# A change to a kernel

A Trainium2 kernel in raw Bass. Each change is traced through the code before it is run; then its result is given, and at the end why.

## The inputs

From the reference program:

~~~python
D_MODEL = 1024
BATCH = 1
SEQ = 1024
DEPTH = 2
CHUNK = 64
Q_BLOCK = 128
RMS_EPS = 1e-6
ROPE_BASE = 10000.0
RET_HEADS = 8
RET_QK_DIM = D_MODEL // RET_HEADS
RET_V_DIM = 2 * RET_QK_DIM
RET_QK_WIDTH = RET_HEADS * RET_QK_DIM
RET_WIDTH = RET_HEADS * RET_V_DIM
RET_IN = 2 * RET_QK_WIDTH + 2 * RET_WIDTH
MLA_HEADS = 8
MLA_NOPE = 128
MLA_ROPE = 64
MLA_V = 128
MLA_WIDTH = MLA_HEADS * MLA_V
Q_LORA = 384
KV_LORA = 256
MLA_IN = Q_LORA + MLA_WIDTH
DEPTH_2 = 1
N_MIXERS = 2
D_FF = 4 * D_MODEL
EPS = 1e-6
GLA_HEADS = 4
GLA_DK = D_MODEL // 2
GLA_DV = D_MODEL
GLA_HEAD_K = GLA_DK // GLA_HEADS
GLA_HEAD_V = GLA_DV // GLA_HEADS
GLA_GATE_RANK = 16
GLA_GATE_NORM = 16.0
GLA_CHUNK = 64
GLA_IN = 2 * GLA_DK + 2 * GLA_DV + GLA_GATE_RANK
FOX_HEADS = 16
FOX_HEAD_DIM = D_MODEL // FOX_HEADS
FOX_BLOCK = 128
FOX_IN = 3 * D_MODEL + FOX_HEADS + D_MODEL
_drawn_inputs = setup_inputs
def setup_inputs(seed=0):
    out = dict(first_inputs(seed))
    for name, value in second_inputs(seed + 1).items():
        if name != "x":
            out[name + "_2"] = value
    return out
def setup_inputs(seed=0):
    import zlib
    import numpy as np
    out = dict(_drawn_inputs(seed))
    spreads = {}
    factors = {'g_kv': 3.085,
     'g_kv_lat': 2.745,
     'g_pre_b': 2.803,
     'g_q_lat': 4.146,
     'g_post_b': 4.077,
     'l0_b_gk_2': 3.667,
     'l0_g_onorm_2': 9.0,
     'l0_norm_ffn_2': 3.868}
    for name, (base, spread) in spreads.items():
        noise = np.random.default_rng([zlib.crc32(name.encode()), seed]).standard_normal(out[name].shape)
        drawn = base * np.exp(spread * noise) if base else spread * noise
        out[name] = __import__('jax').numpy.asarray(drawn.astype(out[name].dtype))
    for name, factor in factors.items():
        out[name] = (out[name] * factor).astype(out[name].dtype)
    return out
~~~

## The kernel

This version passes the check below. Parts that the changes do not touch are left out, as marked.

~~~python
import math
import collections
import functools
import itertools
from contextlib import ExitStack
import concourse.bass as bass
import numpy as np
from concourse import mybir
F32 = mybir.dt.float32
F32R = mybir.dt.float32r
BF16 = mybir.dt.bfloat16
U32 = mybir.dt.uint32
# ... lines 13 to 17 left out
SEQ = 1024
DM = 1024
NT = SEQ // P
KT = DM // P
HALF = 512
# ... lines 23 to 28 left out
MLA_HEADS = 8
NOPE, MROPE, MV = 128, 64, 128
Q_LORA, KV_LORA = 384, 256
GLA_HEADS = 4
GK = 128
# ... lines 34 to 36 left out
GLA_HALF = 64
# ... lines 38 to 43 left out
        half = width // 2
# ... lines 45 to 93 left out
def retention_and_latents(nc, block, held, place, x, x_cols, gain_in, w_wide, w_narrow, gated, w, gain, g_post, x_next, g_kv, g_pre, w_lat, w_gate, g_lat,
# ... lines 95 to 100 left out
    with ExitStack() as ctx:
        def bank(name):
            return ctx.enter_context(nc.psum_tensor(name, [P, HALF], F32))
        sems = []
        def sem(name):
            sems.append(held.enter_context(nc.semaphore(name)))
            return sems[-1]
# ... lines 108 to 148 left out
        def cols(t):
            src = staging if t < 2 else late_cols
# ... lines 151 to 161 left out
        KW = RET_W // P
# ... lines 163 to 167 left out
        ROW_AT = [80, 88] + [8 * i for i in range(8)] + [96, 136, 144, 152, 104, 168]
        wh = [place(f"wa_wh{kt}", [P, DM], F32R, KB * ROW_AT[kt]) for kt in range(KW)]
        wl = [place(f"wa_wl{kt}", [P, DM], F32R, KB * ROW_AT[kt] + 4 * KB) for kt in range(KW)]
# ... lines 171 to 264 left out
        def row_upper(act, kt):
            src, arrived, count = row_place(kt)
            act.wait_ge(arrived, count)
            act.activation(wh[kt][:, :], src, ACT.Copy, scale=gain[:, kt % n_gain:kt % n_gain + 1]).then_inc(wh_done, 1)
        def row_lower(dve, kt):
            dve.wait_ge(wh_done, kt + 1)
            dve.scalar_tensor_tensor(wl[kt][:, :], row_place(kt)[0], gain[:, kt % n_gain:kt % n_gain + 1],
                                     wh[kt][:, :].bitcast(F32), ALU.mult, ALU.subtract).then_inc(wl_done, 1)
# ... lines 273 to 289 left out
        def _(sp):
# ... lines 291 to 354 left out
            for dst, name in ((rcos, "cos_ret"), (rsin, "sin_ret"), (xi, "ret_xi"), (zeta, "ret_zeta"), (carry, "ret_carry")):
                sp.dma_start(dst[:], con[name]).then_inc(con_in, 16)
            load_decay(0, 0)
            load_decay(1, 1)
            def load_row(kt):
                dst, arrived, _ = row_place(kt)
                sp.dma_start(dst, w[kt * P:(kt + 1) * P, :]).then_inc(arrived, 16)
# ... lines 362 to 387 left out
            for t in range(NT):
# ... lines 389 to 392 left out
                if t in (4, 5):
                    dst = (gin, gin1)[t - 4]
# ... lines 395 to 414 left out
        def _(sp):
# ... lines 416 to 427 left out
            def load_row(kt):
                sp.wait_ge(wl_done, {9: 6, 10: 7, 11: 8, 12: 9, 13: 10, 14: 11, 15: 12}[kt])
                dst, arrived, _ = row_place(kt)
                sp.dma_start(dst, w[kt * P:(kt + 1) * P, :]).then_inc(arrived, 16)
# ... lines 432 to 959 left out
        def _(dve):
            def g_lower(t, slot):
                for q in range(NQ):
                    dve.wait_ge(gh_done, t * NQ + q + 1)
                    dve.tensor_tensor(gl[:, slot, 4 * q:4 * q + 4, :], g_ps[q][:, :].rearrange("p (k n) -> p k n", k=4),
                                      gh[:, slot, 4 * q:4 * q + 4, :].bitcast(F32), ALU.subtract).then_inc(gl_done, 1)
# ... lines 966 to 1018 left out
            with dve.Fori(2, NT // 2) as pair:
                for u in range(2):
                    finish(2 * pair + u - 2, u, pair - 1)
                    g_lower(2 * pair + u, u)
# ... lines 1023 to 1043 left out
        def _(pe):
            def project(out, t, weights, at, rows, first_at=None):
                hi, lo = weights
                for kt in rows:
                    if first_at is not None:
# ... lines 1049 to 1060 left out
            def three(out, high, low, start, stop):
                (ah, bh), (al, bl) = high, low
                pe.matmul(out, al, bh, start=start, stop=False)
                pe.matmul(out, ah, bl, start=False, stop=False)
                return pe.matmul(out, ah, bh, start=False, stop=stop)
            def attend(s, h, t, older):
# ... lines 1067 to 1070 left out
                last = three(o_ps[:, 0:RV], (sTh[:, :], vh[:, t % 2, :]), (sTl[:, :], vl[:, t % 2, :]), True, t == 0)
                if t:
                    pe.wait_ge(qTl_done, s + 1)
                    pe.wait_ge(R_done, states(h, t))
                    last = three(o_ps[:, 0:RV], (qTh[:, t % 2, :], Rh[:, :]), (qTl[:, t % 2, :], Rl[:, :]), False, True)
                if t < NT - 1:
                    pe.wait_ge(kzl_done, states(h, t) + 1)
                    last = three(k_ps[:, 0:RV], (kzh[:, t % 2, :], vh[:, t % 2, :]), (kzl[:, t % 2, :], vl[:, t % 2, :]), True, True)
                last.then_inc(attend_mm, 1)
            def scores(s):
                pe.wait_ge(qkT_copied, s + 1)
                if type(s) is not int or s > 0:
                    pe.wait_ge(sT_part, s)
                pe.matmul(s_ps[:, 0:P], qkT[:, 1, :], qkT[:, 0, :], start=True, stop=True).then_inc(s_mm, 1)
            def step(s, h, t, weights, older, pair=None, between=lambda: None, middle=lambda: None):
# ... lines 1086 to 1098 left out
                if pair is not None:
# ... lines 1100 to 1270 left out
Latents = collections.namedtuple("Latents", "ll_done pieces Tl_done split unit_mm unit_done units gate_out stored")
Attended = collections.namedtuple("Attended", "last j_mm s_mm exp_done v_mm g_done g_out qrT_mm cleared")
def attention(place, sems, banks, kv, cq, spare, gains, w_head, silu_gate, con, ident, staging, gated, la, retired):
    kvh, kvl = kv
    cqh, cql = cq
    SCALE = (NOPE + MROPE) ** -0.5
# ... lines 1277 to 1285 left out
    def sem(name):
        return sems("at_" + name)
    raw = sb(high, "raw", [P, 5, P])
    wh = sb(high, "wh", [P, 5, P], F32R)
    wl = sb(high, "wl", [P, 5, P], F32R)
# ... lines 1291 to 1297 left out
    qrT = sb(low, "qrT", [P, MLA_HEADS // 2, SEQ])
    twice = sb(upper, "twice", [P, SEQ])
    cos = sb(high, "cos", [P, NT, MROPE // 2])
    sin = sb(high, "sin", [P, NT, MROPE // 2])
    RW = MLA_HEADS * MROPE
# ... lines 1303 to 1305 left out
    vh, vl = (w[:, 4:8, :].rearrange("p (u a) (b n) -> p u (a b) n", u=2, n=P) for w in spare)
    prob = sb(upper, "prob", [P, 2, SEQ])
    sg = sb(upper, "sg", [P, 2, SEQ])
    early = sb(upper, "early", [P, P], BF16, 2)
    late = sb(upper, "late", [P, P // 2], BF16, 2)
    nmax = sb(upper, "nmax", [P, 2])
    rsum = sb(upper, "rsum", [P, 2])
    rinv = sb(upper, "rinv", [P, 2])
    s_ps, T_ps, j_ps, v_ps = banks
    rope_in, w_in, raw_gained, cleared = sem("rope_in"), sem("w_in"), sem("raw_gained"), sem("cleared")
    sg_in = [sem("sg_in0"), sem("sg_in1")]
    g_out = [sem("g_out0"), sem("g_out1")]
    (all_v_mm, v_copied, r_mm, qr_done, rot_part, qrT_mm, qrT_copied, twice_in, early_set) = (
        sem(n) for n in "all_v_mm v_copied r_mm qr_done rot_part qrT_mm qrT_copied twice_in early_set".split())
    (mask_done, wh_done, wl_done, vh_done, vl_done, rh_done, rl_done, j_mm, jh_done, jl_done, s_mm, max_done,
     exp_done, inv_done, prob_done, T_mm, Th_done, Tl_done, v_mm, g_done) = (
        sem(n) for n in ("mask_done wh_done wl_done vh_done vl_done rh_done rl_done j_mm jh_done jl_done s_mm max_done "
                         "exp_done inv_done prob_done T_mm Th_done Tl_done v_mm g_done").split())
# ... lines 1324 to 1331 left out
        return (h, i - n) if i >= n else (h - 1, i - n + NT)
    def projection(g):
        return ((2, 3, 4), (0, 1))[g // 2], ((cqh, cql), (kvh, kvl))[g // 2], g % 2
    FIRST = (0, 2, 1, 3)
    def last_head(h):
# ... lines 1337 to 1348 stand in the diff
            head(2 * pair + 1, 1, False, 2)
            head(2 * pair + 2, 0, False, 2)
        head(H - 3, 1, False, 2)
        head(H - 2, 0, False, 1)
        head(H - 1, 1, False, 0)
    def sync(sp, meanwhile):
# ... lines 1355 to 1359 left out
        def load_weights(h):
            sp.wait_ge(wl_done, 2 * h)
            sp.dma_start(raw[:], w_head[ds(h, 1), :, :, :].rearrange("a p k n -> p (a k) n")).then_inc(w_in, 16)
        def load_rotary(h, u):
            if type(h) is not int or h:
                sp.wait_ge(rl_done, 2 * h)
            for half in range(2):
                sp.dma_start(twice[half * MROPE:(half + 1) * MROPE, :],
                             qrT[u * MROPE:(u + 1) * MROPE, ds(h // 2, 1), :].rearrange("p a n -> p (a n)"))\
                  .then_inc(twice_in, 16)
        def head(h, u, first, behind):
            if behind:
                load_rotary(h + 1, 1 - u)
            if behind > 1:
                load_weights(h + 2)
            if not behind:
                meanwhile(sp, True)
            if not first:
                store(h - 1, 1 - u)
                if behind:
                    sp.wait_ge(g_out[1 - u], 8 * (h + 1 - (1 - u)))
            if behind:
                load_gate(h + 1, 1 - u)
            else:
                meanwhile(sp, False)
        sp.wait_ge(la.ll_done, la.pieces)
        sp.dma_start(cos[:], con["cos_mla"]).then_inc(rope_in, 16)
        sp.dma_start(sin[:], con["sin_mla"]).then_inc(rope_in, 16)
# ... lines 1388 to 1395 stand in the diff
            if part == 0:
                act.wait_ge(w_in, 16 * h + 16)
            if not first:
                act.wait_ge(j_mm, 3 + part if type(h) is int and h == 1 else 4 * h - 2 + 2 * part)
            for k in ((2, 3, 4), (0, 1))[part]:
                last = act.activation(wh[:, k, :], raw[:, k, :], ACT.Copy, scale=gains[:, k:k + 1])
            last.then_inc(wh_done, 1)
        def v_upper(h, slot):
# ... lines 1404 to 1416 stand in the diff
                act.wait_ge(T_mm, TG * h + g + 1)
                if g == groups(i)[0][0] and (i > 1 or type(h) is not int or h):
                    act.wait_ge(v_mm, 4 * h + i // 2)
                act.activation(pth[:, k0:k0 + nk, i % 2 * P:(i % 2 + 1) * P],
                               T_ps[g % 2][:, 0:nk * P].rearrange("p (k n) -> p k n", n=P), ACT.Copy).then_inc(Th_done, 1)
# ... lines 1422 to 1428 left out
        def head(h, u, first, behind):
            for i in range(NT):
# ... lines 1431 to 1435 left out
                if first and i == 0:
                    project_upper(0, 0, 3, True)
                    w_upper(1, 1)
                hh, g = projection_at(h, i, behind)
                if i == 1 and projected(i, behind):
                    project_upper(hh, 1 - u if behind else u, g)
                if i % 2:
                    transposed_upper(h, i - 1)
                if i != 1 and projected(i, behind):
                    project_upper(hh, 1 - u if behind else u, g)
                if i == 0:
                    r_upper(h, 1)
                if not behind:
# ... lines 1449 to 1452 left out
                if i in (2, 4) and behind > 1:
                    w_upper(h + 2, i // 2 - 1)
                if i == 5:
                    r_upper(h + 1, 0)
        def r_copy(t):
# ... lines 1458 to 1460 left out
            act.activation(qr[:, t % 2, :], (j_ps, v_ps)[t % 2][:, :], ACT.Copy, scale=SCALE).then_inc(qr_done, 1)
# ... lines 1462 to 1466 left out
        w_upper(0, 0, True)
        w_upper(0, 1, True)
        for t in range(NT):
# ... lines 1470 to 1474 left out
            act.activation(qrT[:, :, t * P:(t + 1) * P], T_ps[t % 2][:, :].rearrange("p (a n) -> p a n", a=4),
                           ACT.Copy).then_inc(qrT_copied, 1)
# ... lines 1477 to 1482 left out
        w_upper(1, 0)
# ... lines 1484 to 1486 left out
    def w_lower(dve, h, part):
        dve.wait_ge(wh_done, 2 * h + part + 1)
        for k in ((2, 3, 4), (0, 1))[part]:
            last = dve.scalar_tensor_tensor(wl[:, k, :], raw[:, k, :], gains[:, k:k + 1],
                                            wh[:, k, :].bitcast(F32), ALU.mult, ALU.subtract)
        last.then_inc(wl_done, 1)
    def w_lower_apart(pool, h, part):
        at = slice(*((2, 5), (0, 2))[part])
        n = at.stop - at.start
        pool.wait_ge(wh_done, 2 * h + part + 1)
        pool.tensor_tensor(raw[:, at, :], raw[:, at, :], gains[:, at].unsqueeze(2).broadcast_to([P, n, P]), ALU.mult)\
            .then_inc(raw_gained, 1)
        pool.wait_ge(raw_gained, 2 * h + part - 2)
        pool.tensor_tensor(wl[:, at, :], raw[:, at, :], wh[:, at, :].bitcast(F32), ALU.subtract).then_inc(wl_done, 1)
# ... lines 1501 to 1504 left out
    def r_lower(eng, h, half):
        at = slice(half * HALF, (half + 1) * HALF)
        eng.wait_ge(rh_done, 2 * h + half + 1)
        eng.tensor_tensor(rl[:, at], twice[:, at], rh[:, at].bitcast(F32), ALU.subtract).then_inc(rl_done, 1)
    def gpsimd(pool):
# ... lines 1510 to 1515 left out
        pool.wait_ge(rope_in, 32)
        W = MROPE // 2
# ... lines 1518 to 1536 left out
        pool.sem_clear(retired).then_inc(cleared, 1)
        def head(h, u, first, behind):
# ... lines 1539 to 1541 left out
            if behind:
                v_lower(pool, h + 1, 1 - u)
            for part in range(2):
                if behind > 1:
                    w_lower_apart(pool, h + 2, part)
            if behind:
                r_lower(pool, h + 1, 0)
        v_lower(pool, 0, 0)
        pool.wait_ge(wl_done, 3)
        w_lower_apart(pool, 1, 1)
        heads(pool, head)
# ... lines 1553 to 1559 stand in the diff
            else:
                dve.tensor_tensor(kl[:, u, at], bank[:, :], kh[:, u, at].bitcast(F32), ALU.subtract).then_inc(jl_done, 1)
        def maximum(h, i):
            dve.wait_ge(s_mm, NT * h + i + 1)
            w = (i + 1) * P
            dve.tensor_reduce(nmax[:, i % 2:i % 2 + 1], s_ps[i % 2][:, :, :].rearrange("p a n -> p (a n)")[:, 0:w],
                              AX_X, ALU.max, negate=True).then_inc(max_done, 1)
        def transposed_lower(h, i):
            for g, k0, nk in groups(i):
                dve.wait_ge(Th_done, TG * h + g + 1)
                at = (slice(None), slice(k0, k0 + nk), slice(i % 2 * P, (i % 2 + 1) * P))
# ... lines 1571 to 1580 left out
        def gate(h, j, slot):
# ... lines 1582 to 1584 left out
            at = slice(2 * j * P, (2 * j + 2) * P)
            dve.tensor_tensor(sg[:, slot, at], v_ps[:, 0:2 * P], sg[:, slot, at], ALU.mult).then_inc(g_done, 1)
        def head(h, u, first, behind):
            for i in range(NT):
                maximum(h, i)
                if not behind and i % 2:
# ... lines 1591 to 1598 left out
                hh, g = projection_at(h, i, behind)
                if i == 1 and projected(i, behind):
                    project_lower(hh, 1 - u if behind else u, g)
# ... lines 1602 to 1607 left out
                if i != 1 and projected(i, behind):
                    project_lower(hh, 1 - u if behind else u, g)
                if not behind and i % 2 == 0:
                    meanwhile(dve, i)
        w_lower(dve, 0, 0)
        w_lower(dve, 0, 1)
# ... lines 1614 to 1617 left out
        w_lower(dve, 1, 0)
# ... lines 1619 to 1623 left out
    def tensor(pe, meanwhile):
        def three(out, pairs, start, stop):
            (ah, al), (bh, bl) = pairs
            pe.matmul(out, al, bh, start=start, stop=False)
            pe.matmul(out, ah, bl, start=False, stop=False)
            return pe.matmul(out, ah, bh, start=False, stop=stop)
        def project(h, g, first=False):
            if g % 2 == 0:
                pe.wait_ge(wl_done, 2 * h + g // 2 + 1)
            ks, (sh, sl), half = projection(g)
# ... lines 1634 to 1644 stand in the diff
            if older >= 2:
                pe.wait_ge(exp_done, NT * h + i - 1)
            opening = type(h) is int and h == 0
            if i == 0:
                pe.wait_ge(jl_done, 4 * h + 2 if opening or last_head(h) else 4 * h + 4)
            if (opening or last_head(h)) and i == 4:
                pe.wait_ge(jl_done, 4 * h + 4)
            if i % 4 == 0:
                pe.wait_ge(rl_done, 2 * h + i // 4 + 1)
            q = slice(i * P, (i + 1) * P)
            for c in range(i // 4 + 1):
                n = min(HALF, (i + 1) * P - c * HALF)
                ks = slice(c * HALF, c * HALF + n)
                out = s_ps[i % 2][:, c, 0:n]
                three(out, ((qh[:, u, q], ql[:, u, q]), (kh[:, u, ks], kl[:, u, ks])), True, False)
# ... lines 1660 to 1673 left out
        def values(h, j, slot):
# ... lines 1675 to 1679 left out
            for k in range(2 * j + 2):
                a = P if k == 2 * j + 1 else 0
                last = three(v_ps[:, a:2 * P], ((vh[:, slot, k, :], vl[:, slot, k, :]), (pth[:, k, a:], ptl[:, k, a:])),
                             k == 0, k == 2 * j + 1)
            last.then_inc(v_mm, 1)
        def head(h, u, first, behind):
            for i in range(NT):
# ... lines 1687 to 1689 left out
                hh, g = projection_at(h, i, behind)
                if i == 0 and projected(i, behind):
# ... lines 1692 to 1694 left out
                if i == 1 and projected(i, behind):
# ... lines 1696 to 1702 left out
                if i > 1 and projected(i, behind):
                    project(hh, g)
        def rotary(t):
            if t >= 2:
                pe.wait_ge(qr_done, t - 1)
            for k in range(3):
                last = three((j_ps, v_ps)[t % 2][:, :],
# ... lines 1710 to 1712 left out
        pe.wait_ge(la.Tl_done, la.split)
# ... lines 1714 to 1717 left out
        for t in range(NT):
            if t >= 2:
                pe.wait_ge(v_copied, t - 1)
            for n in range(2):
                for k in range(2):
                    last = three(s_ps[t % 2][:, n, :],
# ... lines 1724 to 1729 left out
            if t >= 2:
                pe.wait_ge(qrT_copied, t - 1)
# ... lines 1732 to 1735 left out
        for g in FIRST[:3]:
# ... lines 1737 to 1739 left out
        pe.wait_ge(qrT_copied, NT)
# ... lines 1741 to 1745 left out
    return (Attended(sg[:, (H - 1) % 2, :], j_mm, s_mm, exp_done, v_mm, g_done, g_out, qrT_mm, cleared),
# ... lines 1747 to 1750 left out
    at = 0
# ... lines 1752 to 1758 left out
def gla_columns(w_in):
    w = w_in.reshape(KT, P, -1)
# ... lines 1761 to 1767 left out
Opening = collections.namedtuple("Opening", "meanwhile programs split wl_done y_mm y_done xl_done x_out attended")
Closing = collections.namedtuple("Closing", "meanwhile programs split wl_done gT_mm gl_done y_mm y_done xl_done xn_done x_out")
def gla_heads(place, sems, banks, xT, gain, w_qk, w_vr, w_low, w_up, b_gk, masks, which, ident, neghalf, staging, arrived, gated, wb):
# ... lines 1771 to 1778 left out
    BT = NT // 2
# ... lines 1780 to 1819 left out
    j_ps, vr_ps, l_ps, T_ps, o_ps, k_ps = banks
    def sem(name):
        return sems("gl_" + name)
# ... lines 1823 to 1825 left out
    (ones_set, low_w_high, low_w_done, low_mm, low_high_done, low_done, up_high_done, up_done, wh_done, wl_done, z_mm, mn_done, d_done, e_done, ln_done, la_done, b_done, sub_done, exp_done,
     mul_done, qk_mm, qk_copied, vr_mm, silu_done, score_mm, part_done, mask_done, attend_mm, R_done,
     o_copied, sq_done, mo_done, ro_done, G_done) = (sem(n) for n in (
        "ones_set low_w_high low_w_done low_mm low_high_done low_done up_high_done up_done wh_done wl_done z_mm mn_done d_done e_done ln_done la_done b_done sub_done exp_done "
        "mul_done qk_mm qk_copied vr_mm silu_done score_mm part_done mask_done attend_mm R_done "
        "o_copied sq_done mo_done ro_done G_done").split())
# ... lines 1832 to 1836 left out
    def gates_of(h, half):
        if half is None:
            return slice(0, SEQ), h + 2
        return slice(half * HALF, (half + 1) * HALF), half + 1
    def queries(c, level):
        at = level * BT * QUERIES
        return lv_main[c][:, at:at + BT * QUERIES].rearrange("p (t n) -> p t n", t=BT)
    def keys(c, level):
        at = NL * BT * QUERIES + (level - 1) * HALF
# ... lines 1846 to 1848 left out
    def own_chunk(src, t):
        if t >= NT - 4:
            return own_qk[src is k][t // 2 - 2][:, t % 2, :]
        return src[:, t * P:(t + 1) * P]
# ... lines 1853 to 1855 left out
    def behind_reference(src, level, r):
        n = GLA_BLOCKS[level]
        return src.rearrange("p (t g x) -> p t g x", t=BT, x=4 * n)[:, :, :, (r + 1) * n:]
    def gate_bank(half, first):
        return vr_ps[half][:, :] if first else j_ps[:, half, :]
# ... lines 1861 to 1869 left out
    def sync(sp, meanwhile):
        def load_piece(h, i):
            sp.wait_ge(wl_done, PIECES * h + i - 1)
            _, _, rows, _ = piece_rows(i)
            src = w_qk if i < 2 else w_vr
            sp.dma_start(raw[:, i % 2, :], src[ds(h, 1), :, rows[0]:rows[-1] + 1, :].rearrange("a p k n -> p (a k n)"))\
# ... lines 1876 to 1902 left out
    def sync_early(sp, t):
        if t == 0:
            for dst, src in ((up_raw, w_up[:, 0:GK]), (bias, b_gk), (mask, masks), (parts, which)):
                sp.dma_start(dst[:], src).then_inc(con_in, 16)
# ... lines 1907 to 1917 left out
    def up_upper(act, h):
        if type(h) is int and h == 0:
# ... lines 1920 to 1937 left out
    def scalar(act, meanwhile):
        def w_upper(h, i):
            piece_upper(act, h, i)
# ... lines 1941 to 1944 left out
        def log_gates(h, half=None):
# ... lines 1946 to 1958 left out
        def qk_copy(h, g):
            act.wait_ge(qk_mm, 4 * h + g + 1)
            dst, scale = ((q, GK ** -0.5), (k, 1.0))[g % 2]
# ... lines 1962 to 2008 left out
        for half in range(2):
# ... lines 2010 to 2069 left out
    def vector(dve, meanwhile):
        def w_lower(h, i):
            piece_lower(dve, h, i)
# ... lines 2073 to 2088 left out
        def sum_gates(h, half=None):
# ... lines 2090 to 2097 left out
        def exponents(h, c, older):
            dve.wait_ge(b_done, c + 1 if type(h) is int and h == 0 else h + 2)
# ... lines 2100 to 2102 left out
            for level, n in enumerate(GLA_BLOCKS):
                if level:
                    src = b[:, at].rearrange("p (g n) -> p g n", n=n)
                    dve.tensor_tensor(keys(c, level).rearrange("p (g n) -> p g n", n=n),
                                      src[:, :, n - 1:n].broadcast_to([P, HALF // n, n]), src, ALU.subtract)
                for r in range(3):
                    src = b[:, at].rearrange("p (t g x) -> p t g x", t=BT, x=4 * n)
# ... lines 2110 to 2113 left out
            src = b[:, at].rearrange("p (t u n) -> p t u n", u=2, n=n)
            dst = halves(c).rearrange("p (t u n) -> p t u n", u=2, n=n)
# ... lines 2116 to 2118 left out
            src = b[:, at].rearrange("p (t n) -> p t n", n=P)
            dve.tensor_tensor(lv_rest[c][:, 1, :].rearrange("p (t n) -> p t n", n=P),
                              src[:, :, P - 1:P].broadcast_to([P, BT, P]), src, ALU.subtract).then_inc(sub_done, 1)
        def products(h, c):
# ... lines 2123 to 2125 left out
            for level in range(NL):
                if level:
                    dve.tensor_tensor(keys(c, level), keys(c, level), k[:, at], ALU.mult)
                for r in range(3):
                    dst = by_reference(c, level, r)
                    dve.tensor_tensor(dst, dst, behind_reference(q[:, at], level, r), ALU.mult)
            dst = halves(c).rearrange("p (t u n) -> p t u n", u=2, n=GLA_HALF)
# ... lines 2133 to 2155 left out
        def gather_weights(s, older):
# ... lines 2157 to 2165 left out
            for level, n in enumerate(GLA_BLOCKS):
                bank, groups = (l_ps, l_ps, T_ps)[level], P // (4 * n)
                for r in range(3):
# ... lines 2169 to 2171 left out
                    dve.copy_predicated(
                        aT_parts[i % 2][:, :].rearrange("p (g x) -> p g x", x=4 * n)[:, :, (r + 1) * n:],
                        mask[:, w:w + groups].unsqueeze(2).broadcast_to([P, groups, x]),
                        bank[:, at:at + groups * x].rearrange("p (g x) -> p g x", x=x)).then_inc(part_done, 1)
# ... lines 2176 to 2185 left out
        def head(h, older, more):
            for t in range(NT):
                step(h * NT + t, h, t, older)
                if more and t < 2:
                    w_lower(h + 1, t)
# ... lines 2191 to 2203 left out
            if more:
                w_lower(h + 1, 2)
                w_lower(h + 1, 3)
                exponents(h + 1, 0, 1)
                w_lower(h + 1, 4)
                w_lower(h + 1, 5)
# ... lines 2210 to 2212 left out
        wb.split[1](dve)
        dve.wait_ge(ones_set, 1)
        split_gates(0, 0)
        for half in range(2):
            wb.split[2](dve, half=half)
        sum_gates(0, 0)
        w_lower(0, 2)
        w_lower(0, 3)
# ... lines 2221 to 2224 left out
        w_lower(0, 4)
        w_lower(0, 5)
# ... lines 2227 to 2237 left out
    def tensor(pe, meanwhile):
        def transposed_product(out, wh_, wl_, cols, half):
            at = slice(half * HALF, (half + 1) * HALF)
# ... lines 2241 to 2245 left out
        def project_low(half):
            at = slice(half * HALF, (half + 1) * HALF)
# ... lines 2248 to 2255 left out
        def gates(h, only=None):
            if only is None:
# ... lines 2258 to 2260 left out
            for half in (range(2) if only is None else (only,)):
                last = pe.matmul(gate_bank(half, only is not None), up[:, :], low[:, half * HALF:(half + 1) * HALF],
                                 start=True, stop=True)
            last.then_inc(z_mm, 1)
        def project_qk(h, g):
            if type(h) is not int or h:
# ... lines 2267 to 2269 left out
            transposed_product(j_ps[:, g % 2, :], qkh, qkl, slice(g % 2 * GK, (g % 2 + 1) * GK), g // 2).then_inc(qk_mm, 1)
# ... lines 2271 to 2282 left out
        def attend(s, t, older):
            c, at = t // BT, slice(t % BT * P, (t % BT + 1) * P)
# ... lines 2285 to 2292 left out
        def scores(s, h, t, older):
            c, at = t // BT, slice(t % BT * P, (t % BT + 1) * P)
# ... lines 2295 to 2332 left out
        for half in range(2):
            wb.split[3](pe, half=half)
# ... lines 2335 to 2348 left out
def attention_closing(place, sems, banks, xT, w, x, g_post, ident, neghalf, staging, arrived, x_next, gated, at):
    KB = 1024
    KW = w.shape[0] // P
    xh, xl = xT
    y_ps, x_ps = banks
    WH_AT, WL_AT = [80, 104, 112, 160, 120, 88, 96, 128], [84, 108, 116, 164, 168, 92, 100, 132]
    wh = [place(f"wb_wh{kt}", [P, DM], F32R, WH_AT[kt] * KB) for kt in range(KW)]
    wl = [place(f"wb_wl{kt}", [P, DM], F32R, WL_AT[kt] * KB) for kt in range(KW)]
# ... lines 2357 to 2365 left out
    ss, ms, rms, sx, mx, rx = (place("wb_" + n, [P, 2], F32, SMALL + 32 * i)
                               for i, n in enumerate("ss ms rms sx mx rx".split()))
    def sem(name):
        return sems("wb_" + name)
# ... lines 2370 to 2373 left out
    (wh_done, wl_done, gh_done, gl_done, y_mm, ss_done, ms_done, rms_done, scaled, y_done,
     sx_done, mx_done, rx_done, xn_done, xT_mm, xh_done, xl_done) = (sem(n) for n in (
        "wh_done wl_done gh_done gl_done y_mm ss_done ms_done rms_done scaled y_done "
        "sx_done mx_done rx_done xn_done xT_mm xh_done xl_done").split())
# ... lines 2378 to 2395 left out
    def sync_meanwhile(sp, opening):
        if opening:
            sp.wait_ge(at.qrT_mm, NT)
            sp.wait_ge(at.cleared, 1)
# ... lines 2400 to 2407 left out
        for kt in range(3, KW):
# ... lines 2409 to 2422 left out
    def w_upper(act, kt):
        act.wait_ge(raw_in[kt % 2], 16 * (kt // 2 + 1))
        if kt == 0:
            act.wait_ge(at.j_mm, 4 * MLA_HEADS)
        if kt == 5:
            act.wait_ge(at.s_mm, NT * MLA_HEADS)
        act.activation(wh[kt][:, :], staging[:, kt % 2, :], ACT.Copy).then_inc(wh_done, 1)
# ... lines 2430 to 2439 left out
        last = act.activation(gh[t % 2][:, 4 * half:n, :], g_place(t)[:, 4 * half:n, :], ACT.Copy)
# ... lines 2441 to 2451 left out
                       accum_out=sx[:, t % 2:t % 2 + 1]).then_inc(sx_done, 1)
    def x_upper(act, t, half):
        act.wait_ge(xT_mm, 2 * t + half + 1)
        act.activation(xh[:, 4 * half:4 * half + 4, t * P:(t + 1) * P],
                       x_ps[half][:, :].rearrange("p (k n) -> p k n", k=4), ACT.Copy).then_inc(xh_done, 1)
# ... lines 2457 to 2471 stand in the diff
        for t in range(1, NT):
            square_y(act, t - 1)
            if t >= 2:
                for half in range(2):
                    x_upper(act, t - 2, half)
# ... lines 2477 to 2482 left out
        for half in range(2):
# ... lines 2484 to 2495 left out
    def w_lower(dve, kt):
        dve.wait_ge(wh_done, kt + 1)
        dve.tensor_tensor(wl[kt][:, :], staging[:, kt % 2, :], wh[kt][:, :].bitcast(F32), ALU.subtract).then_inc(wl_done, 1)
    def g_lower(dve, t, half):
        dve.wait_ge(gh_done, 2 * t + half + 1)
        n = min(4 * half + 4, OWN)
        last = dve.tensor_tensor(glo[t % 2][:, 4 * half:n, :], g_place(t)[:, 4 * half:n, :],
                                 gh[t % 2][:, 4 * half:n, :].bitcast(F32), ALU.subtract)
        if half:
            last = dve.tensor_tensor(glo[t % 2][:, OWN, :], own(t), gh[t % 2][:, OWN, :].bitcast(F32), ALU.subtract)
        last.then_inc(gl_done, 1)
# ... lines 2507 to 2521 left out
    def x_lower(dve, t, half):
        dve.wait_ge(xh_done, 2 * t + half + 1)
        dve.tensor_tensor(xl[:, 4 * half:4 * half + 4, t * P:(t + 1) * P],
                          x_ps[half][:, :].rearrange("p (k n) -> p k n", k=4),
                          xh[:, 4 * half:4 * half + 4, t * P:(t + 1) * P].bitcast(F32), ALU.subtract).then_inc(xl_done, 1)
# ... lines 2527 to 2538 stand in the diff
                g_lower(dve, 1, half)
    def vector(dve, later):
        for t in range(1, NT):
            if t >= 2:
                for half in range(2):
                    x_lower(dve, t - 2, half)
            finish(dve, t - 1)
            if t + 1 < NT:
                for half in range(2):
                    g_lower(dve, t + 1, half)
            scale_x(dve, t - 1)
            later(dve, t)
        for half in range(2):
# ... lines 2552 to 2563 left out
    def multiply(pe, t, kt):
# ... lines 2565 to 2572 left out
        for c in range(2):
            for i, (a, b) in enumerate(((glo, wh), (gh, wl), (gh, wh))):
# ... lines 2575 to 2578 left out
    def tensor_meanwhile(pe, point):
        if point == 0:
            pe.wait_ge(at.cleared, 1)
        for kt in ((0, 1), (2, 3))[point]:
            multiply(pe, 0, kt)
    def tensor(pe):
        for kt in range(4, KW):
# ... lines 2586 to 2596 left out
def gla_closing(place, sems, banks, xT, w, gain, x, ident, neghalf, staging, arrived, x_next, gated, gl, wb):
    KB = 1024
    KW = w.shape[0] // P
# ... lines 2600 to 2603 left out
    WH_AT, WL_AT = [136, 180, 64, 132, 80, 84, 88, 92], [140, 184, 68, 188, 96, 100, 104, 108]
    wh = [place(f"wc_wh{kt}", [P, DM], F32R, WH_AT[kt] * KB) for kt in range(KW)]
    wl = [place(f"wc_wl{kt}", [P, DM], F32R, WL_AT[kt] * KB) for kt in range(KW)]
# ... lines 2607 to 2614 left out
    def sem(name):
        return sems("wc_" + name)
    raw_in = arrived
    g_in, res_in, x_out = ([sem(f"{n}{i}") for i in range(2)] for n in ("g_in", "res_in", "x_out"))
    (wh_done, wl_done, gT_mm, gh_done, gl_done, y_mm, y_done, sx_done, mx_done, rx_done, xn_done, xT_mm, xh_done,
     xl_done) = (sem(n) for n in ("wh_done wl_done gT_mm gh_done gl_done y_mm y_done sx_done mx_done rx_done xn_done xT_mm "
                                  "xh_done xl_done").split())
# ... lines 2622 to 2671 left out
    def w_upper(act, kt):
        act.wait_ge(raw_in[kt % 2], 16 * (kt // 2 + 1))
        if kt == 0:
            act.wait_ge(gl.qk_mm, 4 * GLA_HEADS)
        if kt == 2:
            act.wait_ge(gl.b_done, GLA_HEADS + 1)
        if kt == 3:
            act.wait_ge(gl.mul_done, 2 * GLA_HEADS)
            act.wait_ge(gl.score_mm, GLA_HEADS * NT - 4)
        if kt == 4:
            act.wait_ge(gl.vr_mm, GLA_HEADS * NT)
        act.activation(wh[kt][:, :], staging[:, kt % 2, :], ACT.Copy,
                       scale=gain[:, kt % OWN:kt % OWN + 1]).then_inc(wh_done, 1)
# ... lines 2685 to 2701 left out
    def scalar_meanwhile(act, t):
        if t < 3:
            w_upper(act, t)
        if t == 5:
            w_upper(act, 3)
# ... lines 2707 to 2709 left out
        if t == 7:
            w_upper(act, 4)
            for half in range(2):
                g_upper(act, 1, half)
            w_upper(act, 5)
        if t == 8:
            w_upper(act, 6)
            w_upper(act, 7)
# ... lines 2718 to 2735 left out
    def w_lower(dve, kt):
        dve.wait_ge(wh_done, kt + 1)
        dve.scalar_tensor_tensor(wl[kt][:, :], staging[:, kt % 2, :], gain[:, kt % OWN:kt % OWN + 1],
                                 wh[kt][:, :].bitcast(F32), ALU.mult, ALU.subtract).then_inc(wl_done, 1)
    def g_lower(dve, t, half):
        dve.wait_ge(gh_done, 2 * t + half + 1)
        dve.tensor_tensor(glo[t % 2][:, 4 * half:4 * half + 4, :], g_ps[half][:, :].rearrange("p (k n) -> p k n", k=4),
                          gh[t % 2][:, 4 * half:4 * half + 4, :].bitcast(F32), ALU.subtract).then_inc(gl_done, 1)
# ... lines 2744 to 2761 left out
    def vector_meanwhile(dve, t):
        if t < 3:
            w_lower(dve, t)
        if t == 5:
            w_lower(dve, 3)
        if t == 6:
            for half in range(2):
                g_lower(dve, 0, half)
        if t == 7:
            w_lower(dve, 4)
            for half in range(2):
                g_lower(dve, 1, half)
            w_lower(dve, 5)
        if t == 8:
            w_lower(dve, 6)
            w_lower(dve, 7)
    def vector(dve, later):
        for t in range(1, NT):
            finish(dve, t - 1)
            scale_x(dve, t - 1)
            if t + 1 < NT:
                g_lower(dve, t + 1, 0)
# ... lines 2784 to 2786 left out
            if t + 1 < NT:
                g_lower(dve, t + 1, 1)
        finish(dve, NT - 1)
        scale_x(dve, NT - 1)
    def transpose_g(pe, t, half):
# ... lines 2792 to 2799 left out
        for k in range(4 * half, 4 * half + 4):
            mine = k - (KW - OWN)
            src = sr[:, t, mine * P:(mine + 1) * P] if mine >= 0 else gin[t % 2][:, k, :]
            last = pe.transpose(g_ps[half][:, k % 4 * P:(k % 4 + 1) * P], src, ident[:])
# ... lines 2804 to 2848 left out
        for half in range(2):
# ... lines 2850 to 2853 left out
def feed_forward(place, sems, banks, x, xT, gain, w1, w2, g_final, neghalf, staging, arrived, out, gl, wc):
# ... lines 2855 to 2870 left out
    def sem(name):
        return sems("ff_" + name)
# ... lines 2873 to 2875 left out
        sem(n) for n in ("x_in final_in out_done ss_done ms_done rms_done "
                         "wh_done wl_done f_mm relu_done sq_done hh_done hl_done y_mm y_added fin_done").split())
    END = NC - 1
    def load_w(sp, c, n):
        if n < 4:
            src = w1[ds(c, 1), :, 2 * n:2 * n + 2, :].rearrange("a p k n -> p (a k n)")
        else:
            src = w2[ds(c * HALF + (n - 4) * P, P), :]
        sp.dma_start(raw[:, n % 2, :], src).then_inc(raw_in[n % 2], 16)
# ... lines 2885 to 2911 left out
        for half in range(2):
# ... lines 2913 to 2916 left out
    def w_upper(act, c, n):
        act.wait_ge(raw_in[n % 2], 64 * c + 16 * (n // 2) + 16)
        if n < 4:
            for k in range(2):
                kt = 2 * n + k
                last = act.activation(w1h[n][:, k, :], raw[:, n % 2, k * HALF:(k + 1) * HALF], ACT.Copy,
                                      scale=gain[:, kt:kt + 1])
        else:
            last = act.activation(w2h[n - 4][:, :], raw[:, n % 2, :], ACT.Copy)
        last.then_inc(wh_done, 1)
# ... lines 2927 to 2960 left out
        for half in range(2):
# ... lines 2962 to 2977 left out
    def w_lower(dve, c, n):
        dve.wait_ge(wh_done, 8 * c + n + 1)
        if n < 4:
            for k in range(2):
                kt = 2 * n + k
                last = dve.scalar_tensor_tensor(w1l[n][:, k, :], raw[:, n % 2, k * HALF:(k + 1) * HALF],
                                                gain[:, kt:kt + 1], w1h[n][:, k, :].bitcast(F32),
                                                ALU.mult, ALU.subtract)
        else:
            last = dve.tensor_tensor(w2l[n - 4][:, :], raw[:, n % 2, :], w2h[n - 4][:, :].bitcast(F32), ALU.subtract)
        last.then_inc(wl_done, 1)
# ... lines 2989 to 3031 left out
        for half, at in enumerate(halves):
# ... lines 3033 to 3038 left out
        for at in halves:
# ... lines 3040 to 3058 left out
        def outer(c, t, first, apart=False):
# ... lines 3060 to 3099 left out
def build(nc, t, out):
# ... lines 3101 to 3110 left out
    with ExitStack() as whole:
# ... lines 3112 to 3114 left out
        staging = whole.enter_context(nc.sbuf_tensor("staging", [P, 2, DM], F32))
# ... lines 3116 to 3125 left out
        with ExitStack() as opening:
# ... lines 3127 to 3138 left out
            with ExitStack() as fourth:
                def bank(name, shape=(P, HALF)):
# ... lines 3141 to 3148 left out
        arrived = {stage: [whole.enter_context(nc.semaphore(f"{stage}_arrived{i}")) for i in range(2)]
                   for stage in ("close_b", "gla", "close_c", "ffn")}
        xT = tuple(place(name, [P, KT, SEQ], F32R, at * KB) for name, at in (("x_upper", 0), ("x_lower", 32)))
        with ExitStack() as first:
            def bank(name, shape=(P, HALF)):
# ... lines 3154 to 3156 left out
        with ExitStack() as zeroth:
            def bank(name, shape=(P, HALF)):
# ... lines 3159 to 3161 left out
        with ExitStack() as second:
            def bank(name, shape=(P, HALF)):
# ... lines 3164 to 3174 left out
        later, last = feed_forward(place, sems, (g_ps, y_ps), x3, xT, gain("g_ffn"), t["w_ff1"], t["w_ff2"], t["g_final"],
                                   neghalf, staging, arrived["ffn"], out, gl, wc)
# ... lines 3177 to 3247 left out
~~~

## The check

Each version is built for the chip and then run in the instruction-level simulator with its race detector on. The run must end, and the outputs must be finite and agree with the reference within bounds. A version can fail by a data race, a semaphore race, a deadlock, NaN or inf, wrong values, a read of memory that it has not written, or a refusal by the build. The simulator fills memory that was never written with NaN and refuses most reads of bytes that still belong to an earlier tile. The race detector takes semaphore waits and drains, with what follows from them, as order. Queue order serves between TensorE's matmuls and transposes, except in the row-tile case below; on another engine it does not order a compute instruction's write after an earlier compute instruction's read, whatever the distance. It also counts as data races, when nothing orders them, two engines on one PSUM bank and 32-partition quadrant, reads included; two matmuls from different row tiles of one tiling mode into one bank and quadrant; and two Pool instructions in which different Q7 cores both read or both write the same 16 partitions, the cores being counted from each operand's start partition. A wait on an engine's compute instruction covers its earlier compute instructions. Most reads of SBUF or PSUM bytes last written under another tensor's name are refused, padding included.

## Change 1, to the kernel above

~~~diff
--- before.py
+++ after.py
@@ -1337,12 +1337,14 @@
         return type(h) is int and h == H - 1
     def place_of(h, g, first):
         return FIRST.index(g) if first or last_head(h) else g
-    def project_bank(g, first):
-        return v_ps if first and FIRST.index(g) % 2 else j_ps
+    def second_key_half(h, g):
+        return type(h) is int and h == 1 and g == 1
+    def project_bank(h, g, first):
+        return v_ps if first and FIRST.index(g) % 2 or second_key_half(h, g) else j_ps
     def projected(i, behind):
-        return {2: i < 4, 1: i in (0, 2), 0: i in (0, 1)}[behind]
+        return i < 4 if behind > 1 else i < 2
     def projection_at(h, i, behind):
-        return (h + 1, i) if behind else (h, 2 * i + 1)
+        return (h + 1, i if behind > 1 else 2 * i) if behind else (h, 2 * i + 1)
     def heads(eng, head):
         head(0, 0, True, 2)
         with eng.Fori(0, (H - 4) // 2) as pair:
@@ -1388,8 +1390,11 @@
         sp.dma_start(raw[:], w_head[0, :, :, :]).then_inc(w_in, 16)
         load_gate(0, 0)
         load_weights(1)
-        sp.wait_ge(qrT_copied, NT)
-        load_rotary(0, 0)
+        for late_half in range(2):
+            sp.wait_ge(qrT_copied, NT // 2 * (late_half + 1))
+            at = slice(late_half * HALF, (late_half + 1) * HALF)
+            for half in range(2):
+                sp.dma_start(twice[half * MROPE:(half + 1) * MROPE, at], qrT[0:MROPE, 0, at]).then_inc(twice_in, 16)
         heads(sp, head)
     def scalar(act, meanwhile):
         def w_upper(h, part, first=False):
@@ -1404,13 +1409,13 @@
             wait_alone(act)
             act.activation(vh[:, slot, :, :], v[:, :, ds(h * MV, MV)], ACT.Copy).then_inc(vh_done, 1)
         def r_upper(h, half):
-            act.wait_ge(twice_in, 32 * h + 32)
+            act.wait_ge(twice_in, 32 * half + 32 if type(h) is int and h == 0 else 32 * h + 64)
             at = slice(half * HALF, (half + 1) * HALF)
             act.activation(rh[:, at], twice[:, at], ACT.Copy).then_inc(rh_done, 1)
         def project_upper(h, u, g, first=False):
             act.wait_ge(j_mm, 4 * h + place_of(h, g, first) + 1)
             dst, scale = ((qh, SCALE), (kh, 1.0))[g // 2]
-            act.activation(dst[:, u, g % 2 * HALF:(g % 2 + 1) * HALF], project_bank(g, first)[:, :], ACT.Copy,
+            act.activation(dst[:, u, g % 2 * HALF:(g % 2 + 1) * HALF], project_bank(h, g, first)[:, :], ACT.Copy,
                            scale=scale).then_inc(jh_done, 1)
         def transposed_upper(h, i):
             for g, k0, nk in groups(i):
@@ -1553,7 +1558,7 @@
     def vector(dve, meanwhile):
         def project_lower(h, u, g, first=False):
             dve.wait_ge(jh_done, 4 * h + place_of(h, g, first) + 1)
-            at, bank = slice(g % 2 * HALF, (g % 2 + 1) * HALF), project_bank(g, first)
+            at, bank = slice(g % 2 * HALF, (g % 2 + 1) * HALF), project_bank(h, g, first)
             if g < 2:
                 dve.scalar_tensor_tensor(ql[:, u, at], bank[:, :], SCALE, qh[:, u, at].bitcast(F32),
                                          ALU.mult, ALU.subtract).then_inc(jl_done, 1)
@@ -1634,11 +1639,12 @@
             if first and FIRST.index(g) >= 2:
                 pe.wait_ge(jl_done, FIRST.index(g) - 1)
             if not first:
-                pe.wait_ge(jl_done, 3 if type(h) is int and h == 1 and g == 0 else 4 * h + place_of(h, g, first))
+                pe.wait_ge(jl_done, 3 if type(h) is int and h == 1 and g == 0 else 4 if second_key_half(h, g) else
+                           4 * h + place_of(h, g, first))
             at = slice(half * HALF, (half + 1) * HALF)
             for k in ks:
                 src = k - 2 if g < 2 else k
-                last = three(project_bank(g, first)[:, :], ((wh[:, k, :], wl[:, k, :]), (sh[:, src, at], sl[:, src, at])),
+                last = three(project_bank(h, g, first)[:, :], ((wh[:, k, :], wl[:, k, :]), (sh[:, src, at], sl[:, src, at])),
                              k == ks[0], k == ks[-1])
             last.then_inc(j_mm, 1)
         def scores(h, i, u, older):
@@ -2457,15 +2463,14 @@
     def scalar_meanwhile(act, i):
         if i == 0:
             act.wait_ge(at.cleared, 1)
-        if 1 <= i <= 5:
+        if i in (1, 2):
             w_upper(act, i - 1)
         if i in (5, 6):
+            w_upper(act, i - 3)
             g_upper(act, 0, i - 5)
-        if i == 7:
-            w_upper(act, 5)
         if i == NT:
-            w_upper(act, 6)
-            w_upper(act, 7)
+            for kt in range(4, KW):
+                w_upper(act, kt)
             for half in range(2):
                 g_upper(act, 1, half)
     def scalar(act, later):
@@ -2527,12 +2532,14 @@
     def vector_meanwhile(dve, i):
         if i == 0:
             dve.wait_ge(at.cleared, 1)
-        if 2 <= i <= 6:
-            w_lower(dve, i - 2)
-        if i in (6, 7):
-            g_lower(dve, 0, i - 6)
+        if i in (3, 5, 7):
+            w_lower(dve, (i - 3) // 2)
+        if i == 6:
+            g_lower(dve, 0, 0)
         if i == NT:
-            for kt in (5, 6, 7):
+            w_lower(dve, 3)
+            g_lower(dve, 0, 1)
+            for kt in range(4, KW):
                 w_lower(dve, kt)
         if i == NT + 1:
             for half in range(2):
~~~

### Trace

1. The diff, hunk by hunk.
 - `second_key_half`, `project_bank(h, g, first)`: head 1's g=1 product moves from `j_ps` to `v_ps`.
 - `projected`, `projection_at`: with `behind` 1, g=0 and g=2 move to i=0 and i=1 (they were at 0 and 2).
 - `sync`: the head 0 load of `twice` becomes four DMAs, two per column half, on `twice_in`.
 - `r_upper`: its waits are renumbered. `project_upper` takes the new bank.
 - `project_lower`, `project`: they take the new bank, and head 1's g=1 waits for `jl_done` 4.
 - `scalar_meanwhile`, `vector_meanwhile` of the closing: the order of the `w_upper`, `w_lower` and `g_lower` pieces changes; `staging`, `wh_done`, `wl_done`, `gl_done`.

2. Is `v_ps` free when head 1's g=1 enters it? Head 0 uses the order `FIRST = (0, 2, 1, 3)`, so g=2 and g=3 lie in `v_ps`. The last of them is the fourth lower. The new wait is `jl_done` 4, and each lower waits for `jh_done`, so the ACT read of that bank is covered too. Head 1's g=0 in `j_ps` waits for 3, which covers head 0's g=1. g=2 in `j_ps` waits for 4+2=6, after g=0 and g=1 are lowered. The banks hold.

3. Can `values(0, 0, ...)` overwrite `v_ps` before head 1's g=1 is read? Its own waits are left out. On DVE, `if i == 1 and projected(i, behind): project_lower(...)` is printed before the left-out place that holds the transposed work, and on PE the project at i=2 waits for `jl_done` 6 in program order. A product that needs both transposes 0 and 1 comes after those in the printed structure. Nothing printed shows an overlap. Writer and readers use the same `project_bank(h, g, first)`, and in the Fori h is not an int, so the choice stays `j_ps`.

4. Does the move of the `behind` 1 projection keep its counts? For h=6 the pairs are (7,0) at i=0 and (7,2) at i=1. `place_of(7, 2)` is 1, so PE waits for `jl_done` 29, which is the lower of (7,0) at i=0. `project_upper` waits for `j_mm` 30. ACT and DVE use the same `i == 1` branches as `behind` 2. The last head then projects g=1 and g=3 at i=0 and 1, places 2 and 3. The counts agree.

5. The `twice` load. Formerly `sp.wait_ge(qrT_copied, NT)` came before `load_rotary(0, 0)`, whose two DMAs add 32, and `r_upper(0, ...)` waited for the sum, 32. Now, with NT=8:
 - `qrT_copied` 4, then DMAs A0 and A1 into columns 0:512, +16 each.
 - `qrT_copied` 8, then DMAs B0 and B1 into columns 512:1024, +16 each.
 The reader waits `32 * half + 32`: 32 for half 0 and 64 for half 1. Later heads wait for 32h+64, that is 96 for head 1, which agrees with 64 + 32 per head; `load_rotary(1, ...)` first waits for `rl_done` 2, so those later totals are exact.

6. Must A0 and A1 be what brings `twice_in` to 32? Between the A pair and the B pair SP waits only for `qrT_copied`, never for `twice_in`. The Trainium skill's DMA page states that completion is not FIFO per issuing engine, and that two DMAs in flight on one semaphore let a wait pass with the later one's increments. So A0 with B0, or B0 with B1, or a mixture of engine increments, can make 32.

7. Could ACT hold the B pair back? It would if `r_upper(0, 0)` stood before ACT's last increment of `qrT_copied`, for then B could not be issued until the wait of 32 had passed. The call's line is left out and is not altered by the diff. In the passing code that call waited for 32, and the DMAs that supply 32 were issued only after `qrT_copied` reached 8. ACT itself makes those increments: `ACT.Copy).then_inc(qrT_copied, 1)`. Had the call stood before the eighth, ACT and SP would have waited on each other for ever. So the call comes after the eighth increment, and B can be issued before ACT reaches the wait of 32.

8. Does something else order A before B? PE's `qrT_copied` waits and ACT's copies wait on nothing that A's DMAs raise; no printed instruction before `r_upper(0, 0)` observes `twice_in`. The time between the fourth and eighth copies makes A likely to land first, but time is not an order. The wait of 32 can therefore be met by different increments. The read `twice[:, at]` for columns 0:512 is left without a certain order after A0 and A1 as well, as a consequence of the same wait. The wait of 64 is the full total and is sound.

9. The new sources are initialised: copies t=0 to 3 fill `qrT` columns 0:512, and a count of 4 covers them; 8 covers the rest. Each DMA moves `[64, 512]` to `[64, 512]`, so the shapes agree.

10. The closing. ACT runs w0 and w1 at i=1 and 2, w2 and w3 at i=5 and 6, w4 to w7 at NT. DVE runs l0, l1, l2 at i=3, 5, 7 and l3 to l7 at NT. Each lower follows its upper, and `staging` alternates by `kt % 2`. `g_lower(0, 0)` at i=6 and `g_lower(0, 1)` at NT follow ACT's g pieces at 5 and 6. `multiply(pe, 0, 3)` at point 1 needs l3, now at NT; where point 1 falls is left out, so no cycle is shown.

11. Weighing: the bank move and the projection move close on their printed waits, and the closing shows no fault. The shared `twice_in` is present on every schedule as a structure: two pairs of unordered DMAs and a wait for a partial sum. The forecast is a semaphore race at ACT's wait for 32, with the unordered read of `twice` as its companion.

Verdict before the run: it fails with a semaphore race (chance of passing: 10 in 100).

### Result

The version failed with a semaphore race.

~~~text
SemaphoreRace: Activation (I-10512) waits for semaphore $232 at_twice_in >= 32, which can be met by SP (I-9861) (incremented it to 16), SP (I-9862) (incremented it to 32) and also by SP (I-9864) (incremented it to 48), SP (I-9865) (incremented it to 64): on hardware the wait may pass after either.
~~~

## Why change 1 failed

Another version passed the same check. Against the failing version:

~~~diff
--- before.py
+++ after.py
@@ -1312,7 +1312,7 @@
     rsum = sb(upper, "rsum", [P, 2])
     rinv = sb(upper, "rinv", [P, 2])
     s_ps, T_ps, j_ps, v_ps = banks
-    rope_in, w_in, raw_gained, cleared = sem("rope_in"), sem("w_in"), sem("raw_gained"), sem("cleared")
+    rope_in, w_in, raw_gained, cleared, twice_first_in = (sem(n) for n in "rope_in w_in raw_gained cleared twice_first_in".split())
     sg_in = [sem("sg_in0"), sem("sg_in1")]
     g_out = [sem("g_out0"), sem("g_out1")]
     (all_v_mm, v_copied, r_mm, qr_done, rot_part, qrT_mm, qrT_copied, twice_in, early_set) = (
@@ -1394,7 +1394,7 @@
             sp.wait_ge(qrT_copied, NT // 2 * (late_half + 1))
             at = slice(late_half * HALF, (late_half + 1) * HALF)
             for half in range(2):
-                sp.dma_start(twice[half * MROPE:(half + 1) * MROPE, at], qrT[0:MROPE, 0, at]).then_inc(twice_in, 16)
+                sp.dma_start(twice[half * MROPE:(half + 1) * MROPE, at], qrT[0:MROPE, 0, at])                  .then_inc(twice_in if late_half else twice_first_in, 16)
         heads(sp, head)
     def scalar(act, meanwhile):
         def w_upper(h, part, first=False):
@@ -1409,7 +1409,10 @@
             wait_alone(act)
             act.activation(vh[:, slot, :, :], v[:, :, ds(h * MV, MV)], ACT.Copy).then_inc(vh_done, 1)
         def r_upper(h, half):
-            act.wait_ge(twice_in, 32 * half + 32 if type(h) is int and h == 0 else 32 * h + 64)
+            if type(h) is int and h == 0 and half == 0:
+                act.wait_ge(twice_first_in, 32)
+            else:
+                act.wait_ge(twice_in, 32 * h + 32)
             at = slice(half * HALF, (half + 1) * HALF)
             act.activation(rh[:, at], twice[:, at], ACT.Copy).then_inc(rh_done, 1)
         def project_upper(h, u, g, first=False):
~~~

SP issues two pairs of DMAs on one semaphore: for each `late_half`, two `sp.dma_start(twice[...], qrT[0:MROPE, 0, at]).then_inc(twice_in, 16)`. Between the pairs it waits only for `qrT_copied`, never for `twice_in`. The first pair takes the count to 16 and 32 (I-9861, I-9862), the second to 48 and 64 (I-9864, I-9865). ACT (I-10512) waits `32 * half + 32`, which is 32 for half 0, while all four can be in flight. So 32 can be made by increments of the second pair. ACT may then copy `twice[:, 0:512]` before the first pair has landed.

The deciding rule is in the message and on the Trainium skill's DMA page: completion is not FIFO per issuing engine, and two DMAs in flight that share a semaphore can let a partial count pass. That page reports stale reads on trn2, so a run on a chip could read stale bytes too.

The repair gives the first pair `twice_first_in`, waited to its full 32, and leaves `twice_in` with the second pair, waited at `32 * h + 32`. Both are full totals, so it cures the race. The earlier kernel issued only two DMAs for head 0 and waited for their full 32.

The trace in hindsight. The cause was right: steps 5 and 6 decided it by setting the partial wait of 32 beside four DMAs of 16 that nothing separates. The message gives the same counts, 16, 32, 48 and 64. Step 7 infers a left-out call position, soundly, from the deadlock that the old wait would otherwise have made; the message's pairing of both DMA pairs with one wait agrees. Steps 3 and 10 rest partly on left-out lines (the waits of `values`, the place of point 1). The passing version keeps the bank move, the projection move and the closing's new order, so its pass settles those doubts for the check only. The unordered read of `twice` in step 8 is the same fault's consequence and is gone there.

To carry over. When one DMA load is split into parts that keep a shared semaphore, check whether any wait uses a partial total while later parts can already be issued, ordered neither after that wait nor after the earlier parts' completion; only the full total of the DMAs in flight shows that particular bytes have landed.
